# A change to a kernel

A Trainium2 kernel in raw Bass. Each change is traced through the code before it is run; then its result is given, and at the end why.

## The inputs

From the reference program:

~~~python
D_MODEL = 1024
BATCH = 1
SEQ = 256
DEPTH = 2
DEC_BATCH = 8
DEC_SEQ = 1
PAST_LEN = 2048
PAGE_SIZE = 128
N_HEADS = 8
HEAD_K = D_MODEL // N_HEADS
HEAD_V = D_MODEL // N_HEADS
CHUNK = 32
CONV_W = 3
D_FF = 7 * D_MODEL // 2
N_EXPERTS = 8
TOP_K = 2
N_EVEN = (DEPTH + 1) // 2
N_ODD = DEPTH // 2
EPS = 1e-6
kernel_name = "hgrn2_shortconv_moe_hybrid_step"
F32 = jnp.float32
_drawn_inputs = setup_inputs
def setup_inputs(seed: int = 0) -> dict:
    key = jax.random.key(seed)
    ks = jax.random.split(key, 20)
    n = lambda k, s, sc: jax.random.normal(k, s, F32) * sc
    D = D_MODEL
    return {
        "x_prompt": n(ks[0], (BATCH, SEQ, D), 1.0),
        "x_sample": n(ks[1], (DEC_BATCH, DEC_SEQ, D), 1.0),
        "state_hgrn": n(ks[2], (DEC_BATCH, N_EVEN, N_HEADS, HEAD_K, HEAD_V), 0.5),
        "state_conv": n(ks[3], (DEC_BATCH, N_ODD, CONV_W - 1, D), 1.0),
        "norm_mix": 1.0 + n(ks[4], (DEPTH, D), 0.02),
        "norm_ffn": 1.0 + n(ks[5], (DEPTH, D), 0.02),
        "norm_final": 1.0 + n(ks[6], (D,), 0.02),
        "hgrn_w_in": n(ks[7], (N_EVEN, D, 4 * D), D ** -0.5),
        "hgrn_lb": n(ks[8], (DEPTH + 1, D), 0.1),
        "hgrn_g_norm": 1.0 + n(ks[9], (N_EVEN, D), 0.02),
        "hgrn_w_out": n(ks[10], (N_EVEN, D, D), D ** -0.5),
        "conv_w_in": n(ks[11], (N_ODD, D, 3 * D), D ** -0.5),
        "conv_w": n(ks[12], (N_ODD, CONV_W, D), CONV_W ** -0.5),
        "conv_w_out": n(ks[13], (N_ODD, D, D), D ** -0.5),
        "ffn_w1": n(ks[14], (N_EVEN, D, D_FF), D ** -0.5),
        "ffn_w3": n(ks[15], (N_EVEN, D, D_FF), D ** -0.5),
        "ffn_w2": n(ks[16], (N_EVEN, D_FF, D), D_FF ** -0.5),
        "moe_router": n(ks[17], (N_ODD, D, N_EXPERTS), D ** -0.5),
        "moe_w1": n(ks[18], (N_ODD, N_EXPERTS, D, D_FF), D ** -0.5),
        "moe_w3": n(jax.random.fold_in(ks[19], 0), (N_ODD, N_EXPERTS, D, D_FF), D ** -0.5),
        "moe_w2": n(jax.random.fold_in(ks[19], 1), (N_ODD, N_EXPERTS, D_FF, D), D_FF ** -0.5),
    }
def setup_inputs(seed=0):
    import zlib
    import numpy as np
    out = dict(_drawn_inputs(seed))
    spreads = {}
    factors = {}
    for name, (base, spread) in spreads.items():
        noise = np.random.default_rng([zlib.crc32(name.encode()), seed]).standard_normal(out[name].shape)
        drawn = base * np.exp(spread * noise) if base else spread * noise
        out[name] = __import__('jax').numpy.asarray(drawn.astype(out[name].dtype))
    for name, factor in factors.items():
        out[name] = (out[name] * factor).astype(out[name].dtype)
    return out
~~~

## The kernel

This version passes the check below. Parts that the changes do not touch are left out, as marked.

~~~python
from contextlib import ExitStack
import concourse.bass as bass
from concourse import mybir
ALU = mybir.AluOpType
ACT = mybir.ActivationFunctionType
AX = mybir.AxisListType
F32 = mybir.dt.float32
F32R = mybir.dt.float32r
BF16 = mybir.dt.bfloat16
I32 = mybir.dt.int32
P = 128
EPS = 1e-6
RAW = 3
SPLIT = 3
AHEAD = 2
def build(nc, x_prompt, x_sample, state_hgrn, state_conv, norm_mix, norm_ffn, norm_final,
          hgrn_w_in, hgrn_lb, hgrn_g_norm, hgrn_w_out, conv_w_in, conv_w, conv_w_out,
          ffn_w1, ffn_w3, ffn_w2, moe_router, moe_w1, moe_w3, moe_w2,
          y_prompt, y_sample, hgrn_prompt, hgrn_sample, conv_prompt, conv_sample):
    D = x_prompt.shape[2]
    TP = x_prompt.shape[1]
    B = x_sample.shape[0]
    T = TP + B
    DT = D // P
    BLK = TP // P
    TT = BLK + 1
    CH = 32
    CPB = P // CH
    NC = TP // CH
    FF = ffn_w1.shape[2]
    FW = 512
    FB = FF // FW
    E = moe_router.shape[2]
    CW = 4096
    PW = CW // 2
    rows = [P] * BLK + [B]
    C_IN, C_OUT = 0, 8
    C_FFN = C_OUT + 2
    C_CIN = C_FFN + 3 * FB
    C_COUT = C_CIN + 6
    C_MOE = C_COUT + 2
    JOB = 3 * FB
    assert C_MOE % RAW == 0 and JOB % RAW == 0 and C_FFN * 2 + 4 == 24
    def kp(w):
        return w.rearrange("(k p) n -> p k n", p=P)
    with ExitStack() as ctx:
        top = [(nc.sbuf_base + 63) // 64 * 64]
        def at(name, shape, dt, offset):
            return nc.alloc_sbuf_tensor_at(name, shape, dt, offset=offset)
        def size(shape, dt):
            n = 2 if dt == BF16 else 4
            for s in shape[1:]:
                n *= s
            return (n + 31) // 32 * 32
        def keep(name, shape, dt=F32):
            t = at(name, shape, dt, top[0])
            top[0] += size(shape, dt)
            return t
        raw = keep("raw", [P, RAW, CW])
        whi = keep("whi", [P, SPLIT, PW], F32R)
        wlo = keep("wlo", [P, SPLIT, PW], F32R)
        xT = keep("xT", [P, DT, T])
# ... lines 63 to 65 left out
        ident = keep("ident", [P, P])
        ones = keep("ones", [P, P])
        causal = keep("causal", [P, P])
        before = keep("before", [P, P])
        iota = keep("iota", [P, P])
        VN = {"mix0": 0, "mix1": 8, "ffn0": 16, "ffn1": 24, "final": 32, "lb0": 40, "lb1": 48,
              "lb2": 56, "gn": 64, "cw0": 72, "cw1": 80, "cw2": 88}
        NV = 96
# ... lines 74 to 80 left out
        def region(offset, *specs):
            out = []
            for name, shape, dt in specs:
                out.append(at(name, shape, dt, offset))
                offset += size(shape, dt)
                assert offset <= nc.sbuf_usable_end, (name, offset)
            return out, offset
# ... lines 88 to 108 left out
        UE = 2 + TP + 3 * B
# ... lines 110 to 113 left out
        (xtok, xgh, xgl, pm, pw, pwt, hs, hx, hth, htl, ysb, zero), o = region(
            R0, ("xtok", [P, TT, D], F32), ("xgh", [P, DT, P], F32R), ("xgl", [P, DT, P], F32R),
            ("pm", [P, TT, P], F32), ("pw", [P, TT, P], F32), ("pwt", [P, T], F32),
            ("hs", [P, FW], F32), ("hx", [P, FW], F32), ("hth", [P, 4, P], F32R),
            ("htl", [P, 4, P], F32R), ("ysb", [P, D], F32), ("zero", [P, FW], BF16))
        NS = 3 * E
        (lg, tk, oh1, oh2, sel, wt, iote, valid, ptab, cnt, flag), o = region(
            o, ("lg", [P, TT, E], F32), ("tk", [P, 10, TT], F32), ("oh1", [P, TT, E], F32),
            ("oh2", [P, TT, E], F32), ("sel", [P, TT, E], F32), ("wt", [P, TT, E], F32),
            ("iote", [P, E], F32), ("valid", [P, TT], F32), ("ptab", [P, TT, NS], F32),
            ("cnt", [P, E], F32), ("flag", [P, NS + 8], I32))
        assert o <= N0
        (yrows,), _ = region(R0 + 45000 // 64 * 64, ("yrows", [P, TT, D], F32))
        Q = [ctx.enter_context(nc.psum_tensor(f"Q{i}", [P, 4, 512], F32)) for i in range(2)]
        sems = {}
        def sem(name):
            if name not in sems:
                sems[name] = ctx.enter_context(nc.semaphore(name))
            return sems[name]
# ... lines 133 to 139 left out
        def quad(name):
            return Q[place[name][0]]
        def ss_bank(which):
            return Q[0][:, 3, :] if which == "final" else quad("ss_" + which)[:, 0, :]
        def quad_free(name):
            return sem(f"quad_free{place[name][0]}")
        def before_quad(eng, name):
            _, nth = place[name]
            if nth:
                eng.wait_ge(quad_free(name), 2 * nth)
        def let_go(name):
            return quad_free(name)
        raw_loaded = [sem(f"raw_loaded{i}") for i in range(RAW)]
        hi_done, lo_done, used = sem("hi_done"), sem("lo_done"), sem("pieces_used")
        block = ctx.enter_context(nc.Block())
        def out_state(sp, h):
            sp.wait_ge(sem("state_new"), h + 1)
            sp.wait_ge(sem("state_read"), h + 1)
            sp.dma_start(hgrn_sample[:, 0, h].rearrange("b k v -> k b v"), st[:, h % 2, :, :]
                         ).then_inc(sem("state_out"), 16)
        def jobs(eng, job):
            with eng.Fori(0, E) as e:
                job(e, e, e)
            eng.wait_ge(sem("flags"), 1)
            more = eng.value_load(flag[0:1, NS:NS + 1], min_val=0, max_val=1)
            with eng.If(more > 0):
                count = eng.alloc_register("jobs_done")
                eng.reg_mov(count, E)
                with eng.Fori(1, 3) as c:
                    with eng.Fori(0, E) as e:
                        col = c * E + e
                        here = eng.value_load(flag[0:1, bass.ds(col, 1)], min_val=0, max_val=1)
                        with eng.If(here > 0):
                            k = eng.snap(count, min_val=E, max_val=3 * E)
                            job(k, e, col)
                            eng.reg_add(count, count, 1)
                            eng.nop()
                        eng.end_ifs()
                        eng.nop()
            eng.end_ifs()
        def turn_x(t_, t, rows):
            r = rows[t]
            for d in range(DT):
                mm = t_.transpose(quad(f"xt{t}")[0:r, d // 4, P * (d % 4):P * (d % 4 + 1)],
                                  xn[:, d, P * t:P * t + r], ident[:, :])
            return mm
        @block.sync
        def _(sp):
            def chunk(n, src, slot=None):
                if slot is None:
                    slot = n % RAW
                if not isinstance(n, int) or n >= RAW:
                    sp.wait_ge(lo_done, n * 2 - (2 * RAW - 2))
                k, w = src.shape[1], src.shape[2]
                dst = raw[:, slot, :].rearrange("p (k w) -> p k w", k=k)
                sp.dma_start(dst, src).then_inc(raw_loaded[slot], 16)
# ... lines 196 to 213 left out
            for h in range(DT):
                if h == 0:
                    sp.wait_ge(sem("q2_ready"), 1)
                if h >= 2:
                    sp.wait_ge(sem("state_out"), 16 * (h - 1))
                sp.dma_start(st[:, h % 2, :, :], state_hgrn[:, 0, h].rearrange("b k v -> k b v")
                             ).then_inc(sem(f"state_in{h % 2}"), 16)
# ... lines 221 to 234 left out
            def expert(w, e, k0, kn):
                tiles = w.shape[2] // P
                return w[0].rearrange("e (k p) n -> p (e k) n", p=P)[:, bass.ds(e * tiles + k0, kn), :]
            def job(k, e, col):
                n = k * JOB + C_MOE
                chunk(n, expert(moe_w1, e, 0, DT)[:, :, 0:FW], 0)
                chunk(n + 1, expert(moe_w3, e, 0, DT)[:, :, 0:FW], 1)
                with sp.Fori(0, FB - 1) as i:
                    m = n + i * 3 + 2
                    cols = bass.ds(i * FW + FW, FW)
                    chunk(m, expert(moe_w1, e, 0, DT)[:, :, cols], 2)
                    chunk(m + 1, expert(moe_w3, e, 0, DT)[:, :, cols], 0)
                    chunk(m + 2, expert(moe_w2, e, i * 4, 4), 1)
                chunk(n + (JOB - 1), expert(moe_w2, e, 4 * (FB - 1), 4), 2)
            jobs(sp, job)
            sp.wait_ge(sem("y_rows"), 2)
            sp.dma_start(y_prompt[0].rearrange("(b p) d -> p b d", p=P), yrows[:, 0:BLK, :]
                         ).then_inc(sem("stored"), 16)
            sp.dma_start(y_sample[:, 0, :], yrows[0:B, BLK, :]).then_inc(sem("stored"), 16)
            sp.wait_ge(sem("stored"), 32)
            sp.wait_ge(sem("state_out"), 16 * DT)
            sp.wait_ge(sem("prompt_state_out"), 32)
            sp.wait_ge(sem("conv_out"), 48)
        @block.gpsimd
        def _(pool):
            g = nc.gpsimd
            made = sem("pool_made")
            g.memset(ident[:, :], 0.0).then_inc(made, 1)
            g.memset(ones[:, :], 1.0).then_inc(made, 1)
            g.memset(causal[:, :], 1.0).then_inc(made, 1)
            g.memset(before[:, :], 1.0).then_inc(made, 1)
            g.memset(eps[:, :], EPS).then_inc(made, 1)
            g.iota(iota[:, :], [[1, P]], base=0, channel_multiplier=0,
                   allow_small_or_imprecise_dtypes=True).then_inc(made, 1)
            pool.wait_ge(made, 6)
            g.affine_select(out=ident[:, :], in_=ident[:, :], compare_op=ALU.not_equal, fill=1.0,
# ... lines 271 to 291 left out
        def _(act):
            a = nc.scalar
            emitted = [0]
            def hi(p, slot, half, buf):
                n3 = (p // 2) // RAW + 1 if isinstance(p, int) else None
                if n3 is not None:
                    act.wait_ge(raw_loaded[slot], 16 * n3)
                    if p >= SPLIT:
                        act.wait_ge(used, p - SPLIT + 1)
                a.activation(whi[:, buf, :], raw[:, slot, PW * half:PW * (half + 1)],
                             ACT.Copy).then_inc(hi_done, 1)
            def split_to(p):
                while emitted[0] < p:
                    q = emitted[0]
                    hi(q, (q // 2) % RAW, q % 2, q % SPLIT)
                    emitted[0] += 1
            def step(p):
                split_to(p + 1 + AHEAD)
                act.wait_ge(used, p + 1)
            def norm(which, split):
                act.wait_ge(sem("x_ready_" + which), 1)
                for j in range(2):
                    a.activation(sq[:, 4 * j:4 * j + 4, :], xT[:, 4 * j:4 * j + 4, :], ACT.Square
                                 ).then_inc(sem("sq_" + which), 1)
                act.wait_ge(sem("ss_done_" + which), 1)
                a.activation(rs[:, :], ss_bank(which)[:, 0:T], ACT.Sqrt, bias=eps[:, :],
                             scale=1.0 / D).then_inc(sem("rs_" + which), 1)
                if split:
                    for j in range(2):
                        act.wait_ge(sem("xn_" + which), 4 * j + 4)
                        a.activation(xh[:, 4 * j:4 * j + 4, :], xn[:, 4 * j:4 * j + 4, :], ACT.Copy
                                     ).then_inc(sem("xh_" + which), 1)
# ... lines 324 to 393 left out
            def ffn_silu(b, p):
                act.wait_ge(used, p)
                if not isinstance(b, int) or b >= 1:
                    act.wait_ge(sem("fx_ready"), b)
                a.activation(fs[:, :, :], Q[0][:, :, 0:T], ACT.Silu).then_inc(sem("fs_ready"), 1)
            def ffn_high(b, w2_used):
                act.wait_ge(sem("fx_ready"), b + 1)
                if w2_used is not None:
                    act.wait_ge(used, w2_used)
                a.activation(fh[:, :, :], fx[:, :, :], ACT.Copy).then_inc(sem("fh_ready"), 1)
            def hi_rel(base, reg):
                n = base // 2
                act.wait_ge(raw_loaded[n % RAW], (reg + (n // RAW + 1)) * 16)
                act.wait_ge(used, reg * 6 + (base - SPLIT + 1))
                a.activation(whi[:, base % SPLIT, :],
                             raw[:, n % RAW, PW * (base % 2):PW * (base % 2 + 1)],
                             ACT.Copy).then_inc(hi_done, 1)
# ... lines 411 to 455 left out
            a.activation(xtok[:, 0, :].rearrange("p (j n) -> p j n", j=2), quad("xt0")[:, 0:2, :],
                         ACT.Copy).then_inc(sem("xtok_act"), 1)
            act.wait_ge(sem("xtok_act"), 1)
            act.sem_inc(let_go("xt0"), 2)
            act.wait_ge(sem("xt_turned"), 3)
            a.activation(xtok[0:B, 2, :].rearrange("p (j n) -> p j n", j=2), quad("xt2")[0:B, 0:2, :],
                         ACT.Copy).then_inc(sem("xtok_act"), 1)
            M0 = 2 * C_MOE
            def job(k, e, col):
                pk = k * (2 * JOB) + M0
                def hi_m(q, reg=None):
                    n = q // 2
                    loads = k * (JOB // RAW) + (n // RAW + C_MOE // RAW + 1)
                    free = pk + (q - SPLIT + 1)
                    if reg is not None:
                        loads, free = loads + reg, free + reg * 6
                    act.wait_ge(raw_loaded[n % RAW], loads * 16)
                    act.wait_ge(used, free)
                    a.activation(whi[:, q % SPLIT, :],
                                 raw[:, n % RAW, PW * (q % 2):PW * (q % 2 + 1)],
                                 ACT.Copy).then_inc(hi_done, 1)
                def silu(nth, last):
                    act.wait_ge(used, last)
                    act.wait_ge(sem("hx_ready"), nth + 1)
                    a.activation(hs[:, :], Q[0][:, 0, :], ACT.Silu).then_inc(sem("hs_ready"), 1)
                def high(nth, w2_used):
                    act.wait_ge(sem("h_turned"), nth + 1)
                    act.wait_ge(used, w2_used)
                    a.activation(hth[:, :, :].rearrange("p a s -> p (a s)"), Q[0][:, 2, :], ACT.Copy
                                 ).then_inc(sem("hth_ready"), 1)
                kb = k * FB
                hi_m(0)
                hi_m(1)
                act.wait_ge(sem("xg_mm"), k + 1)
                a.activation(xgh[:, :, :].rearrange("p (j d) s -> p j (d s)", j=2), Q[1][:, 2:4, :],
                             ACT.Copy).then_inc(sem("xgh_ready"), 1)
                act.wait_ge(sem("pwt_mm"), k + 1)
                a.activation(pwt[:, :], Q[0][:, 3, 0:T], ACT.Copy).then_inc(sem("pwt_ready"), 1)
                hi_m(2)
                hi_m(3)
                silu(kb, pk + 2)
                hi_m(4)
                hi_m(5)
                with act.Fori(0, FB - 1) as i:
                    hi_m(6, i)
                    hi_m(7, i)
                    silu(kb + i + 1, pk + i * 6 + 6)
                    high(kb + i, pk + i * 6 + 4)
                    hi_m(8, i)
                    hi_m(9, i)
                    hi_m(10, i)
                    hi_m(11, i)
                high(kb + FB - 1, pk + 6 * (FB - 1) + 4)
                act.wait_ge(used, pk + 2 * JOB)
                a.activation(ysb[:, 0:512], Q[1][:, 0, :], ACT.Copy).then_inc(sem("y_act"), 1)
            jobs(act, job)
            norm("final", False)
            act.wait_ge(sem("y_turned"), 1)
            a.activation(yrows[:, 0, :].rearrange("p (j n) -> p j n", j=2), Q[1][:, 0:2, :],
                         ACT.Copy).then_inc(sem("y_row0"), 1)
            act.wait_ge(sem("y_turned"), 3)
            a.activation(yrows[0:B, 2, :].rearrange("p (j n) -> p j n", j=2), Q[0][0:B, 0:2, :],
                         ACT.Copy).then_inc(sem("y_rows"), 1)
            act.wait_ge(sem("y_row0"), 1)
        @block.vector
        def _(dve):
# ... lines 522 to 524 left out
            def then(ins):
                chained[0] += 1
                ins.then_inc(sem("dve_chain"), 1)
                dve.wait_ge(sem("dve_chain"), chained[0])
            def lo_ins(slot, half, buf):
                v.tensor_tensor(wlo[:, buf, :], raw[:, slot, PW * half:PW * (half + 1)],
                                whi[:, buf, :].bitcast(F32), ALU.subtract).then_inc(lo_done, 1)
            def split_to(p):
                while emitted[0] < p:
                    q = emitted[0]
                    dve.wait_ge(hi_done, q + 1)
                    lo_ins((q // 2) % RAW, q % 2, q % SPLIT)
                    emitted[0] += 1
            def step(p):
                split_to(p + 1 + AHEAD)
                dve.wait_ge(used, p + 1)
            def vec(name, d):
                return vecs[:, VN[name] + d:VN[name] + d + 1]
            def norm(which, split, gain):
                dve.wait_ge(sem("rs_" + which), 1)
                if which != "final":
                    dve.sem_inc(let_go("ss_" + which), 2)
                then(v.reciprocal(rstd[:, :], rs[:, :]))
                for d in range(DT):
                    v.scalar_tensor_tensor(out=xn[:, d, :], in0=xT[:, d, :], scalar=vec(gain, d),
                                           in1=rstd[:, :], op0=ALU.mult, op1=ALU.mult
                                           ).then_inc(sem("xn_" + which), 1)
                if split:
                    for j in range(2):
                        dve.wait_ge(sem("xh_" + which), j + 1)
                        v.tensor_tensor(xl[:, 4 * j:4 * j + 4, :], xn[:, 4 * j:4 * j + 4, :],
                                        xh[:, 4 * j:4 * j + 4, :].bitcast(F32), ALU.subtract
                                        ).then_inc(sem("xl_" + which), 1)
# ... lines 558 to 611 left out
            def chunks(t, c0, c1):
                return t[:, :, CH * c0:CH * c1].rearrange("p h (c t) -> p h c t", t=CH)
# ... lines 614 to 691 left out
            def add_quad(name, c, p):
                step(p)
                step(p + 1)
                then(v.tensor_tensor(xT[:, 4 * c:4 * c + 4, :], xT[:, 4 * c:4 * c + 4, :],
                                     quad(name)[:, :, 0:T], ALU.add))
                dve.sem_inc(let_go(name), 2)
# ... lines 698 to 703 left out
            def lo_rel(base, reg):
                n = base // 2
                dve.wait_ge(hi_done, reg * 6 + (base + 1))
                lo_ins(n % RAW, base % 2, base % SPLIT)
            def ffn_mul(b, last):
                dve.wait_ge(used, last)
                dve.wait_ge(sem("fs_ready"), b + 1)
                if not isinstance(b, int) or b >= 1:
                    dve.wait_ge(sem("fl_ready"), b)
                v.tensor_tensor(fx[:, :, :], fs[:, :, :], Q[1][:, :, 0:T], ALU.mult
                                ).then_inc(sem("fx_ready"), 1)
            def ffn_low(b):
                dve.wait_ge(sem("fh_ready"), b + 1)
                v.tensor_tensor(fl[:, :, :], fx[:, :, :], fh[:, :, :].bitcast(F32), ALU.subtract
                                ).then_inc(sem("fl_ready"), 1)
            def ffn_add(b, j, last):
                if j == 0:
                    dve.wait_ge(sem("w2_half"), b + 1)
                else:
                    dve.wait_ge(used, last)
                v.tensor_tensor(xT[:, 4 * j:4 * j + 4, :], xT[:, 4 * j:4 * j + 4, :],
                                Q[j][:, :, 0:T], ALU.add).then_inc(sem("x_added"), 1)
# ... lines 726 to 812 left out
            def bc(t):
                return t.unsqueeze(2).to_broadcast([P, TT, E])
# ... lines 815 to 857 left out
            dve.sem_inc(sem("hx_ready"), 1)
            dve.sem_inc(sem("y_dve"), 1)
            dve.sem_inc(sem("x_scattered"), DT)
            dve.sem_inc(sem("flags"), 1)
            dve.sem_inc(sem("moe_ready"), 1)
            M0 = 2 * C_MOE
            def job(k, e, col):
                pk = k * (2 * JOB) + M0
                def lo_m(q, reg=None):
                    n = q // 2
                    w = pk + (q + 1)
                    dve.wait_ge(hi_done, w if reg is None else w + reg * 6)
                    lo_ins(n % RAW, q % 2, q % SPLIT)
                def mul(nth, last):
                    dve.wait_ge(used, last)
                    dve.wait_ge(sem("hs_ready"), nth + 1)
                    v.tensor_tensor(hx[:, :], hs[:, :], Q[0][:, 1, :], ALU.mult
                                    ).then_inc(sem("hx_ready"), 1)
                def low(nth):
                    dve.wait_ge(sem("hth_ready"), nth + 1)
                    v.tensor_tensor(htl[:, :, :].rearrange("p a s -> p (a s)"), Q[0][:, 2, :],
                                    hth[:, :, :].rearrange("p a s -> p (a s)").bitcast(F32),
                                    ALU.subtract).then_inc(sem("htl_ready"), 1)
                kb = k * FB
                for t in range(TT):
                    r = rows[t]
                    v.tensor_scalar(pm[0:r, t, :], iota[0:r, :], ptab[0:r, t, bass.ds(col, 1)],
                                    None, ALU.is_equal).then_inc(sem("pm_ready"), 1)
                for t in range(TT):
                    r = rows[t]
                    v.tensor_scalar(pw[0:r, t, :], iota[0:r, :], ptab[0:r, t, bass.ds(col, 1)],
                                    wt[0:r, t, bass.ds(e, 1)], ALU.is_equal, ALU.mult
                                    ).then_inc(sem("pm_ready"), 1)
                lo_m(0)
                lo_m(1)
                dve.wait_ge(sem("xgh_ready"), k + 1)
                v.tensor_tensor(xgl[:, :, :].rearrange("p (j d) s -> p j (d s)", j=2),
                                Q[1][:, 2:4, :],
                                xgh[:, :, :].rearrange("p (j d) s -> p j (d s)", j=2).bitcast(F32),
                                ALU.subtract).then_inc(sem("xgl_ready"), 1)
                lo_m(2)
                lo_m(3)
                lo_m(4)
                lo_m(5)
                mul(kb, pk + 4)
                with dve.Fori(0, FB - 1) as i:
                    lo_m(6, i)
                    lo_m(7, i)
                    low(kb + i)
                    lo_m(8, i)
                    lo_m(9, i)
                    mul(kb + i + 1, pk + i * 6 + 8)
                    lo_m(10, i)
                    lo_m(11, i)
                low(kb + FB - 1)
                dve.wait_ge(used, pk + 2 * JOB)
                v.tensor_copy(ysb[:, 512:1024], Q[1][:, 1, :]).then_inc(sem("y_dve"), 1)
                for d in range(DT):
                    dve.wait_ge(sem("scatter_mm"), k * DT + (d + 1))
                    v.tensor_tensor(xT[:, d, :], xT[:, d, :], Q[1][:, 2 + d % 2, 0:T], ALU.add
                                    ).then_inc(sem("x_scattered"), 1)
                dve.wait_ge(sem("x_scattered"), k * DT + 2 * DT)
            jobs(dve, job)
            dve.sem_inc(sem("x_ready_final"), 1)
# ... lines 922 to 929 left out
        def _(pe):
# ... lines 931 to 948 left out
            def sum_squares(which):
                if which != "final":
                    before_quad(pe, "ss_" + which)
                out = ss_bank(which)[:, 0:T]
                for j in range(2):
                    pe.wait_ge(sem("sq_" + which), j + 1)
                    for d in range(4 * j, 4 * j + 4):
                        mm = t_.matmul(out, ones[:, :], sq[:, d, :], start=(d == 0),
                                       stop=(d == DT - 1))
                mm.then_inc(sem("ss_done_" + which), 1)
            def three(out, w, lo, wslice, xhi, xlo, start, stop, **kw):
                t_.matmul(out, w[wslice], xhi, start=start, stop=False, **kw)
                t_.matmul(out, w[wslice], xlo, start=False, stop=False, **kw)
                return t_.matmul(out, lo[wslice], xhi, start=False, stop=stop, **kw)
# ... lines 963 to 1131 left out
            for t in range(2):
                before_quad(pe, f"xt{t}")
                turn_x(t_, t, rows).then_inc(sem("xt_turned"), 1)
            pe.wait_ge(sem("sel_ready"), 1)
            before_quad(pe, "rank")
# ... lines 1137 to 1144 left out
            before_quad(pe, "xt2")
            turn_x(t_, 2, rows).then_inc(sem("xt_turned"), 1)
            pe.wait_ge(sem("moe_ready"), 1)
            pe.wait_ge(sem("xtok_act"), 2)
            M0 = 2 * C_MOE
            def job(k, e, col):
                pk = k * (2 * JOB) + M0
                def piece(q, reg):
                    pe.wait_ge(lo_done, pk + (q + 1) if reg is None else pk + reg * 6 + (q + 1))
                def up_m(bank, q, reg):
                    for half in range(2):
                        piece(q + half, reg)
                        buf = (q + half) % SPLIT
                        for c in range(4):
                            kt = 4 * half + c
                            w = slice(FW * c, FW * (c + 1))
                            out = Q[0][:, bank, :]
                            t_.matmul(out, xgh[:, kt, :], whi[:, buf, w], start=(kt == 0), stop=False)
                            t_.matmul(out, xgh[:, kt, :], wlo[:, buf, w], start=False, stop=False)
                            mm = t_.matmul(out, xgl[:, kt, :], whi[:, buf, w], start=False,
                                           stop=(kt == DT - 1))
                        mm.then_inc(used, 1)
                def turn(nth):
                    pe.wait_ge(sem("hx_ready"), nth + 2)
                    for c in range(4):
                        mm = t_.transpose(Q[0][:, 2, P * c:P * (c + 1)], hx[:, P * c:P * (c + 1)],
                                          ident[:, :])
                    mm.then_inc(sem("h_turned"), 1)
                def down_m(nth, q, reg, last):
                    pe.wait_ge(sem("htl_ready"), nth + 1)
                    for half in range(2):
                        piece(q + half, reg)
                        buf = (q + half) % SPLIT
                        for c in range(2):
                            f = 2 * half + c
                            for j in range(2):
                                w = slice(D * c + 512 * j, D * c + 512 * (j + 1))
                                out = Q[1][:, j, :]
                                for lhs, rhs in ((hth, whi), (hth, wlo), (htl, whi)):
                                    mm = t_.matmul(out, lhs[:, f, :], rhs[:, buf, w], start=False,
                                                   stop=(last and f == 3 and lhs is htl),
                                                   skip_group_check=True)
                        mm.then_inc(used, 1)
                kb = k * FB
                pe.wait_ge(sem("pm_ready"), k * (2 * TT) + TT)
                pe.wait_ge(sem("x_scattered"), k * DT + DT)
                for d in range(DT):
                    for t in range(TT):
                        r = rows[t]
                        mm = t_.matmul(Q[1][:, 2 + d // 4, P * (d % 4):P * (d % 4 + 1)],
                                       xtok[0:r, t, P * d:P * (d + 1)], pm[0:r, t, :],
                                       start=(t == 0), stop=(t == TT - 1))
                mm.then_inc(sem("xg_mm"), 1)
                pe.wait_ge(sem("pm_ready"), k * (2 * TT) + 2 * TT)
                for t in range(TT):
                    r = rows[t]
                    mm = t_.transpose(Q[0][:, 3, P * t:P * t + r], pw[0:r, t, :], ident[0:r, 0:r])
                mm.then_inc(sem("pwt_mm"), 1)
                pe.wait_ge(sem("y_dve"), k + 1)
                for j in range(2):
                    t_.matmul(Q[1][:, j, :], zero[:, 0:P], zero[:, :], start=True, stop=False,
                              skip_group_check=True)
                pe.wait_ge(sem("xgl_ready"), k + 1)
                up_m(0, 0, None)
                up_m(1, 2, None)
                with pe.Fori(0, FB - 1) as i:
                    pe.wait_ge(sem("hs_ready"), kb + i + 1)
                    up_m(0, 4, i)
                    turn(kb + i)
                    up_m(1, 6, i)
                    down_m(kb + i, 8, i, False)
                turn(kb + FB - 1)
                down_m(kb + FB - 1, 4 + 6 * (FB - 1), None, True)
                pe.wait_ge(sem("y_act"), k + 1)
                pe.wait_ge(sem("y_dve"), k + 2)
                pe.wait_ge(sem("pwt_ready"), k + 1)
                for d in range(DT):
                    if d >= 2:
                        pe.wait_ge(sem("x_scattered"), k * DT + (DT + d - 1))
                    t_.matmul(Q[1][:, 2 + d % 2, 0:T], ysb[:, P * d:P * (d + 1)], pwt[:, :],
                              start=True, stop=True).then_inc(sem("scatter_mm"), 1)
            jobs(pe, job)
# ... lines 1227 to 1234 left out
_INS = ["x_prompt", "x_sample", "state_hgrn", "state_conv", "norm_mix", "norm_ffn", "norm_final",
        "hgrn_w_in", "hgrn_lb", "hgrn_g_norm", "hgrn_w_out", "conv_w_in", "conv_w", "conv_w_out",
        "ffn_w1", "ffn_w3", "ffn_w2", "moe_router", "moe_w1", "moe_w3", "moe_w2"]
_OUTS = [(1, 256, 1024), (8, 1, 1024), (1, 1, 8, 128, 128), (8, 1, 8, 128, 128), (1, 1, 2, 1024),
         (8, 1, 2, 1024)]
def kernel(**inputs):
# ... lines 1241 to 1246 left out
    for name in _INS:
        a = _np.ascontiguousarray(inputs[name])
        arrays[f"in_{name}"] = a
        args.append(nc.dram_tensor(f"in_{name}", a.shape, _mybir.dt.from_np(a.dtype), kind="ExternalInput").ap())
    for i, shape in enumerate(_OUTS):
        args.append(nc.dram_tensor(f"out_{i}", shape, _mybir.dt.float32, kind="ExternalOutput").ap())
# ... lines 1253 to 1256 left out
~~~

## The check

Each version is built for the chip and then run in the instruction-level simulator with its race detector on. The run must end, and the outputs must be finite and agree with the reference within bounds. A version can fail by a data race, a semaphore race, a deadlock, NaN or inf, wrong values, a read of memory that it has not written, or a refusal by the build. The simulator fills memory that was never written with NaN and refuses most reads of bytes that still belong to an earlier tile.

## Change 1, to the kernel above

~~~diff
--- before.py
+++ after.py
@@ -157,10 +157,11 @@
             sp.wait_ge(sem("state_read"), h + 1)
             sp.dma_start(hgrn_sample[:, 0, h].rearrange("b k v -> k b v"), st[:, h % 2, :, :]
                          ).then_inc(sem("state_out"), 16)
-        def jobs(eng, job):
-            with eng.Fori(0, E) as e:
-                job(e, e, e)
-            eng.wait_ge(sem("flags"), 1)
+        def jobs(eng, head, body):
+            head(0, 0, 0)
+            with eng.Fori(0, E - 1) as e:
+                body(e, e, e, True)
+            body(E - 1, E - 1, E - 1, False)
             more = eng.value_load(flag[0:1, NS:NS + 1], min_val=0, max_val=1)
             with eng.If(more > 0):
                 count = eng.alloc_register("jobs_done")
@@ -171,7 +172,8 @@
                         here = eng.value_load(flag[0:1, bass.ds(col, 1)], min_val=0, max_val=1)
                         with eng.If(here > 0):
                             k = eng.snap(count, min_val=E, max_val=3 * E)
-                            job(k, e, col)
+                            head(k, e, col)
+                            body(k, e, col, False)
                             eng.reg_add(count, count, 1)
                             eng.nop()
                         eng.end_ifs()
@@ -235,7 +237,9 @@
             def expert(w, e, k0, kn):
                 tiles = w.shape[2] // P
                 return w[0].rearrange("e (k p) n -> p (e k) n", p=P)[:, bass.ds(e * tiles + k0, kn), :]
-            def job(k, e, col):
+            def head(k, e, col):
+                pass
+            def body(k, e, col, ahead):
                 n = k * JOB + C_MOE
                 chunk(n, expert(moe_w1, e, 0, DT)[:, :, 0:FW], 0)
                 chunk(n + 1, expert(moe_w3, e, 0, DT)[:, :, 0:FW], 1)
@@ -246,7 +250,10 @@
                     chunk(m + 1, expert(moe_w3, e, 0, DT)[:, :, cols], 0)
                     chunk(m + 2, expert(moe_w2, e, i * 4, 4), 1)
                 chunk(n + (JOB - 1), expert(moe_w2, e, 4 * (FB - 1), 4), 2)
-            jobs(sp, job)
+                if not isinstance(k, int):
+                    return
+                sp.wait_ge(sem("flags"), 1)
+            jobs(sp, head, body)
             sp.wait_ge(sem("y_rows"), 2)
             sp.dma_start(y_prompt[0].rearrange("(b p) d -> p b d", p=P), yrows[:, 0:BLK, :]
                          ).then_inc(sem("stored"), 16)
@@ -461,54 +468,68 @@
             a.activation(xtok[0:B, 2, :].rearrange("p (j n) -> p j n", j=2), quad("xt2")[0:B, 0:2, :],
                          ACT.Copy).then_inc(sem("xtok_act"), 1)
             M0 = 2 * C_MOE
-            def job(k, e, col):
+            act.wait_ge(sem("moe_ready"), 1)
+            def hi_m(k, q, reg=None):
+                n = q // 2
+                loads = k * (JOB // RAW) + (n // RAW + C_MOE // RAW + 1)
+                free = k * (2 * JOB) + (M0 + q - SPLIT + 1)
+                if reg is not None:
+                    loads, free = loads + reg, free + reg * 6
+                act.wait_ge(raw_loaded[n % RAW], loads * 16)
+                act.wait_ge(used, free)
+                a.activation(whi[:, q % SPLIT, :],
+                             raw[:, n % RAW, PW * (q % 2):PW * (q % 2 + 1)],
+                             ACT.Copy).then_inc(hi_done, 1)
+            def silu(nth, last):
+                act.wait_ge(used, last)
+                act.wait_ge(sem("hx_ready"), nth + 1)
+                a.activation(hs[:, :], Q[0][:, 0, :], ACT.Silu).then_inc(sem("hs_ready"), 1)
+            def gathered(k):
+                act.wait_ge(sem("xg_mm"), k + 1)
+                act.wait_ge(used, k * (2 * JOB) + (M0 - 2))
+                a.activation(xgh[:, :, :].rearrange("p (j d) s -> p j (d s)", j=2), Q[1][:, 2:4, :],
+                             ACT.Copy).then_inc(sem("xgh_ready"), 1)
+            def head(k, e, col):
+                hi_m(k, 0)
+                hi_m(k, 1)
+                gathered(k)
+                hi_m(k, 2)
+                hi_m(k, 3)
+                silu(k * FB, k * (2 * JOB) + (M0 + 2))
+            def body(k, e, col, ahead):
                 pk = k * (2 * JOB) + M0
-                def hi_m(q, reg=None):
-                    n = q // 2
-                    loads = k * (JOB // RAW) + (n // RAW + C_MOE // RAW + 1)
-                    free = pk + (q - SPLIT + 1)
-                    if reg is not None:
-                        loads, free = loads + reg, free + reg * 6
-                    act.wait_ge(raw_loaded[n % RAW], loads * 16)
-                    act.wait_ge(used, free)
-                    a.activation(whi[:, q % SPLIT, :],
-                                 raw[:, n % RAW, PW * (q % 2):PW * (q % 2 + 1)],
-                                 ACT.Copy).then_inc(hi_done, 1)
-                def silu(nth, last):
-                    act.wait_ge(used, last)
-                    act.wait_ge(sem("hx_ready"), nth + 1)
-                    a.activation(hs[:, :], Q[0][:, 0, :], ACT.Silu).then_inc(sem("hs_ready"), 1)
                 def high(nth, w2_used):
                     act.wait_ge(sem("h_turned"), nth + 1)
                     act.wait_ge(used, w2_used)
                     a.activation(hth[:, :, :].rearrange("p a s -> p (a s)"), Q[0][:, 2, :], ACT.Copy
                                  ).then_inc(sem("hth_ready"), 1)
                 kb = k * FB
-                hi_m(0)
-                hi_m(1)
-                act.wait_ge(sem("xg_mm"), k + 1)
-                a.activation(xgh[:, :, :].rearrange("p (j d) s -> p j (d s)", j=2), Q[1][:, 2:4, :],
-                             ACT.Copy).then_inc(sem("xgh_ready"), 1)
+                hi_m(k, 4)
                 act.wait_ge(sem("pwt_mm"), k + 1)
+                act.wait_ge(sem("scatter_mm"), k * DT + DT)
                 a.activation(pwt[:, :], Q[0][:, 3, 0:T], ACT.Copy).then_inc(sem("pwt_ready"), 1)
-                hi_m(2)
-                hi_m(3)
-                silu(kb, pk + 2)
-                hi_m(4)
-                hi_m(5)
+                hi_m(k, 5)
                 with act.Fori(0, FB - 1) as i:
-                    hi_m(6, i)
-                    hi_m(7, i)
+                    hi_m(k, 6, i)
+                    hi_m(k, 7, i)
                     silu(kb + i + 1, pk + i * 6 + 6)
                     high(kb + i, pk + i * 6 + 4)
-                    hi_m(8, i)
-                    hi_m(9, i)
-                    hi_m(10, i)
-                    hi_m(11, i)
-                high(kb + FB - 1, pk + 6 * (FB - 1) + 4)
+                    hi_m(k, 8, i)
+                    hi_m(k, 9, i)
+                    hi_m(k, 10, i)
+                    hi_m(k, 11, i)
+                high(kb + (FB - 1), pk + (6 * (FB - 1) + 4))
+                if ahead:
+                    hi_m(k + 1, 0)
+                    gathered(k + 1)
+                    hi_m(k + 1, 1)
                 act.wait_ge(used, pk + 2 * JOB)
                 a.activation(ysb[:, 0:512], Q[1][:, 0, :], ACT.Copy).then_inc(sem("y_act"), 1)
-            jobs(act, job)
+                if ahead:
+                    hi_m(k + 1, 2)
+                    hi_m(k + 1, 3)
+                    silu((k + 1) * FB, pk + (2 * JOB + 2))
+            jobs(act, head, body)
             norm("final", False)
             act.wait_ge(sem("y_turned"), 1)
             a.activation(yrows[:, 0, :].rearrange("p (j n) -> p j n", j=2), Q[1][:, 0:2, :],
@@ -858,16 +879,45 @@
             dve.sem_inc(sem("hx_ready"), 1)
             dve.sem_inc(sem("y_dve"), 1)
             dve.sem_inc(sem("x_scattered"), DT)
+            dve.sem_inc(sem("scatter_mm"), DT)
             dve.sem_inc(sem("flags"), 1)
             dve.sem_inc(sem("moe_ready"), 1)
             M0 = 2 * C_MOE
-            def job(k, e, col):
+            def lo_m(k, q, reg=None):
+                n = q // 2
+                w = k * (2 * JOB) + (M0 + q + 1)
+                dve.wait_ge(hi_done, w if reg is None else w + reg * 6)
+                lo_ins(n % RAW, q % 2, q % SPLIT)
+            def places(k, e, col):
+                for t in range(TT):
+                    r = rows[t]
+                    v.tensor_scalar(pm[0:r, t, :], iota[0:r, :], ptab[0:r, t, bass.ds(col, 1)],
+                                    None, ALU.is_equal).then_inc(sem("pm_ready"), 1)
+                for t in range(TT):
+                    r = rows[t]
+                    v.tensor_scalar(pw[0:r, t, :], iota[0:r, :], ptab[0:r, t, bass.ds(col, 1)],
+                                    wt[0:r, t, bass.ds(e, 1)], ALU.is_equal, ALU.mult
+                                    ).then_inc(sem("pm_ready"), 1)
+            def gathered(k):
+                dve.wait_ge(sem("xgh_ready"), k + 1)
+                v.tensor_tensor(xgl[:, :, :].rearrange("p (j d) s -> p j (d s)", j=2),
+                                Q[1][:, 2:4, :],
+                                xgh[:, :, :].rearrange("p (j d) s -> p j (d s)", j=2).bitcast(F32),
+                                ALU.subtract).then_inc(sem("xgl_ready"), 1)
+            def scattered(k):
+                for d in range(DT):
+                    dve.wait_ge(sem("scatter_mm"), k * DT + (DT + d + 1))
+                    v.tensor_tensor(xT[:, d, :], xT[:, d, :], Q[1][:, 2 + d % 2, 0:T], ALU.add
+                                    ).then_inc(sem("x_scattered"), 1)
+            def head(k, e, col):
+                places(k, e, col)
+                lo_m(k, 0)
+                lo_m(k, 1)
+                gathered(k)
+                lo_m(k, 2)
+                lo_m(k, 3)
+            def body(k, e, col, ahead):
                 pk = k * (2 * JOB) + M0
-                def lo_m(q, reg=None):
-                    n = q // 2
-                    w = pk + (q + 1)
-                    dve.wait_ge(hi_done, w if reg is None else w + reg * 6)
-                    lo_ins(n % RAW, q % 2, q % SPLIT)
                 def mul(nth, last):
                     dve.wait_ge(used, last)
                     dve.wait_ge(sem("hs_ready"), nth + 1)
@@ -879,45 +929,34 @@
                                     hth[:, :, :].rearrange("p a s -> p (a s)").bitcast(F32),
                                     ALU.subtract).then_inc(sem("htl_ready"), 1)
                 kb = k * FB
-                for t in range(TT):
-                    r = rows[t]
-                    v.tensor_scalar(pm[0:r, t, :], iota[0:r, :], ptab[0:r, t, bass.ds(col, 1)],
-                                    None, ALU.is_equal).then_inc(sem("pm_ready"), 1)
-                for t in range(TT):
-                    r = rows[t]
-                    v.tensor_scalar(pw[0:r, t, :], iota[0:r, :], ptab[0:r, t, bass.ds(col, 1)],
-                                    wt[0:r, t, bass.ds(e, 1)], ALU.is_equal, ALU.mult
-                                    ).then_inc(sem("pm_ready"), 1)
-                lo_m(0)
-                lo_m(1)
-                dve.wait_ge(sem("xgh_ready"), k + 1)
-                v.tensor_tensor(xgl[:, :, :].rearrange("p (j d) s -> p j (d s)", j=2),
-                                Q[1][:, 2:4, :],
-                                xgh[:, :, :].rearrange("p (j d) s -> p j (d s)", j=2).bitcast(F32),
-                                ALU.subtract).then_inc(sem("xgl_ready"), 1)
-                lo_m(2)
-                lo_m(3)
-                lo_m(4)
-                lo_m(5)
+                lo_m(k, 4)
+                lo_m(k, 5)
                 mul(kb, pk + 4)
+                if ahead:
+                    dve.wait_ge(sem("pwt_mm"), k + 1)
+                    places(k + 1, e + 1, col + 1)
                 with dve.Fori(0, FB - 1) as i:
-                    lo_m(6, i)
-                    lo_m(7, i)
+                    lo_m(k, 6, i)
+                    lo_m(k, 7, i)
                     low(kb + i)
-                    lo_m(8, i)
-                    lo_m(9, i)
+                    lo_m(k, 8, i)
+                    lo_m(k, 9, i)
                     mul(kb + i + 1, pk + i * 6 + 8)
-                    lo_m(10, i)
-                    lo_m(11, i)
-                low(kb + FB - 1)
+                    lo_m(k, 10, i)
+                    lo_m(k, 11, i)
+                low(kb + (FB - 1))
+                if ahead:
+                    lo_m(k + 1, 0)
+                    gathered(k + 1)
+                    lo_m(k + 1, 1)
                 dve.wait_ge(used, pk + 2 * JOB)
                 v.tensor_copy(ysb[:, 512:1024], Q[1][:, 1, :]).then_inc(sem("y_dve"), 1)
-                for d in range(DT):
-                    dve.wait_ge(sem("scatter_mm"), k * DT + (d + 1))
-                    v.tensor_tensor(xT[:, d, :], xT[:, d, :], Q[1][:, 2 + d % 2, 0:T], ALU.add
-                                    ).then_inc(sem("x_scattered"), 1)
+                if ahead:
+                    lo_m(k + 1, 2)
+                    lo_m(k + 1, 3)
+                scattered(k)
                 dve.wait_ge(sem("x_scattered"), k * DT + 2 * DT)
-            jobs(dve, job)
+            jobs(dve, head, body)
             dve.sem_inc(sem("x_ready_final"), 1)
             norm("final", False, "final")
             dve.wait_ge(sem("y_turned"), 2)
@@ -1147,45 +1186,23 @@
             pe.wait_ge(sem("moe_ready"), 1)
             pe.wait_ge(sem("xtok_act"), 2)
             M0 = 2 * C_MOE
-            def job(k, e, col):
-                pk = k * (2 * JOB) + M0
-                def piece(q, reg):
-                    pe.wait_ge(lo_done, pk + (q + 1) if reg is None else pk + reg * 6 + (q + 1))
-                def up_m(bank, q, reg):
-                    for half in range(2):
-                        piece(q + half, reg)
-                        buf = (q + half) % SPLIT
-                        for c in range(4):
-                            kt = 4 * half + c
-                            w = slice(FW * c, FW * (c + 1))
-                            out = Q[0][:, bank, :]
-                            t_.matmul(out, xgh[:, kt, :], whi[:, buf, w], start=(kt == 0), stop=False)
-                            t_.matmul(out, xgh[:, kt, :], wlo[:, buf, w], start=False, stop=False)
-                            mm = t_.matmul(out, xgl[:, kt, :], whi[:, buf, w], start=False,
-                                           stop=(kt == DT - 1))
-                        mm.then_inc(used, 1)
-                def turn(nth):
-                    pe.wait_ge(sem("hx_ready"), nth + 2)
+            def piece(k, q, reg):
+                w = k * (2 * JOB) + (M0 + q + 1)
+                pe.wait_ge(lo_done, w if reg is None else w + reg * 6)
+            def up_m(bank, k, q, reg):
+                for half in range(2):
+                    piece(k, q + half, reg)
+                    buf = (q + half) % SPLIT
                     for c in range(4):
-                        mm = t_.transpose(Q[0][:, 2, P * c:P * (c + 1)], hx[:, P * c:P * (c + 1)],
-                                          ident[:, :])
-                    mm.then_inc(sem("h_turned"), 1)
-                def down_m(nth, q, reg, last):
-                    pe.wait_ge(sem("htl_ready"), nth + 1)
-                    for half in range(2):
-                        piece(q + half, reg)
-                        buf = (q + half) % SPLIT
-                        for c in range(2):
-                            f = 2 * half + c
-                            for j in range(2):
-                                w = slice(D * c + 512 * j, D * c + 512 * (j + 1))
-                                out = Q[1][:, j, :]
-                                for lhs, rhs in ((hth, whi), (hth, wlo), (htl, whi)):
-                                    mm = t_.matmul(out, lhs[:, f, :], rhs[:, buf, w], start=False,
-                                                   stop=(last and f == 3 and lhs is htl),
-                                                   skip_group_check=True)
-                        mm.then_inc(used, 1)
-                kb = k * FB
+                        kt = 4 * half + c
+                        w = slice(FW * c, FW * (c + 1))
+                        out = Q[0][:, bank, :]
+                        t_.matmul(out, xgh[:, kt, :], whi[:, buf, w], start=(kt == 0), stop=False)
+                        t_.matmul(out, xgh[:, kt, :], wlo[:, buf, w], start=False, stop=False)
+                        mm = t_.matmul(out, xgl[:, kt, :], whi[:, buf, w], start=False,
+                                       stop=(kt == DT - 1))
+                    mm.then_inc(used, 1)
+            def gather(k):
                 pe.wait_ge(sem("pm_ready"), k * (2 * TT) + TT)
                 pe.wait_ge(sem("x_scattered"), k * DT + DT)
                 for d in range(DT):
@@ -1200,30 +1217,61 @@
                     r = rows[t]
                     mm = t_.transpose(Q[0][:, 3, P * t:P * t + r], pw[0:r, t, :], ident[0:r, 0:r])
                 mm.then_inc(sem("pwt_mm"), 1)
-                pe.wait_ge(sem("y_dve"), k + 1)
-                for j in range(2):
-                    t_.matmul(Q[1][:, j, :], zero[:, 0:P], zero[:, :], start=True, stop=False,
-                              skip_group_check=True)
-                pe.wait_ge(sem("xgl_ready"), k + 1)
-                up_m(0, 0, None)
-                up_m(1, 2, None)
-                with pe.Fori(0, FB - 1) as i:
-                    pe.wait_ge(sem("hs_ready"), kb + i + 1)
-                    up_m(0, 4, i)
-                    turn(kb + i)
-                    up_m(1, 6, i)
-                    down_m(kb + i, 8, i, False)
-                turn(kb + FB - 1)
-                down_m(kb + FB - 1, 4 + 6 * (FB - 1), None, True)
+            def scatter(k):
                 pe.wait_ge(sem("y_act"), k + 1)
                 pe.wait_ge(sem("y_dve"), k + 2)
-                pe.wait_ge(sem("pwt_ready"), k + 1)
                 for d in range(DT):
                     if d >= 2:
                         pe.wait_ge(sem("x_scattered"), k * DT + (DT + d - 1))
                     t_.matmul(Q[1][:, 2 + d % 2, 0:T], ysb[:, P * d:P * (d + 1)], pwt[:, :],
                               start=True, stop=True).then_inc(sem("scatter_mm"), 1)
-            jobs(pe, job)
+            def head(k, e, col):
+                gather(k)
+                pe.wait_ge(sem("xgl_ready"), k + 1)
+                up_m(0, k, 0, None)
+            def body(k, e, col, ahead):
+                def turn(nth):
+                    pe.wait_ge(sem("hx_ready"), nth + 2)
+                    for c in range(4):
+                        mm = t_.transpose(Q[0][:, 2, P * c:P * (c + 1)], hx[:, P * c:P * (c + 1)],
+                                          ident[:, :])
+                    mm.then_inc(sem("h_turned"), 1)
+                def down_m(nth, q, reg, last):
+                    pe.wait_ge(sem("htl_ready"), nth + 1)
+                    for half in range(2):
+                        piece(k, q + half, reg)
+                        buf = (q + half) % SPLIT
+                        for c in range(2):
+                            f = 2 * half + c
+                            for j in range(2):
+                                w = slice(D * c + 512 * j, D * c + 512 * (j + 1))
+                                out = Q[1][:, j, :]
+                                for lhs, rhs in ((hth, whi), (hth, wlo), (htl, whi)):
+                                    mm = t_.matmul(out, lhs[:, f, :], rhs[:, buf, w], start=False,
+                                                   stop=(last and f == 3 and lhs is htl),
+                                                   skip_group_check=True)
+                        mm.then_inc(used, 1)
+                kb = k * FB
+                up_m(1, k, 2, None)
+                for j in range(2):
+                    t_.matmul(Q[1][:, j, :], zero[:, 0:P], zero[:, :], start=True, stop=False,
+                              skip_group_check=True)
+                with pe.Fori(0, FB - 1) as i:
+                    pe.wait_ge(sem("hs_ready"), kb + i + 1)
+                    up_m(0, k, 4, i)
+                    turn(kb + i)
+                    up_m(1, k, 6, i)
+                    down_m(kb + i, 8, i, False)
+                turn(kb + (FB - 1))
+                if ahead:
+                    gather(k + 1)
+                down_m(kb + (FB - 1), 4 + 6 * (FB - 1), None, True)
+                if ahead:
+                    pe.wait_ge(sem("xgl_ready"), k + 2)
+                    up_m(0, k + 1, 0, None)
+                pe.wait_ge(sem("pwt_ready"), k + 1)
+                scatter(k)
+            jobs(pe, head, body)
             sum_squares("final")
             pe.wait_ge(sem("xn_final"), DT)
             for t, (q, bank) in enumerate(((1, 0), (1, 2), (0, 0))):
~~~

### Trace

1. Hunks in order.
- `jobs` takes `head, body`. It runs `head(0, 0, 0)`, then `Fori(0, E - 1)` with `ahead=True`, then `body(E - 1, ..., False)`. The shared `flags` wait is gone.
- The overflow path calls `head(k, e, col)` then `body(k, e, col, False)`.
- sync: empty `head`. `body` holds the loads, and waits `flags` only when `k` is a Python int.
- scalar: early `moe_ready` wait; `hi_m`, `silu`, `gathered` lifted out; `pwt` copy gated by `scatter_mm`; pieces 0 to 3, `xgh` and the first silu of job k+1 sit in the tail of job k.
- vector: `scatter_mm` seeded with DT; `places(k + 1, ...)` writes `pm`/`pw` early; `xgl` and `lo_m` of k+1 in the tail; `scattered` waits with a DT offset.
- tensor: `gather`, `scatter`, `head`, `body`. The gather of k+1 (Q[1] banks 2 and 3, Q[0] bank 3) stands between the last `turn` and the last `down_m`; `up_m` of k+1 stands before `scatter(k)`; the `y_dve` k+1 wait is gone.

2. Constants: DT = 8, TT = 3, E = 8, FB = 7, JOB = 21, 2*JOB = 42. C_FFN = 10, C_CIN = 31, C_COUT = 37, C_MOE = 39, M0 = 78.

3. Is the flag table still safe to load without the shared wait? On vector, `dve.sem_inc(sem("flags"), 1)` precedes `dve.sem_inc(sem("moe_ready"), 1)`. scalar now waits `moe_ready`, tensor already did, and sync waits `flags` in `body(7, ...)` because k is an int there. Vector wrote the table itself; its closing lines are left out. Nothing printed is lost for the other three.

4. Do the pieces keep one order? Tensor consumes 0,1 in `head`, 2,3 in `up_m(1, k, 2, None)`, then per i: 4,5 / 6,7 / 8,9. At i = 0 that ends at 9, at i = 3 at 27, at i = 5 at 39. The last `down_m` takes 4 + 36 = 40 and 41, and `up_m(0, k + 1, 0, None)` takes 42 and 43. Scalar emits 4,5, then 6..11 up to 36..41, then 0,1,2,3 of k+1. Vector's `lo_m` follows the same order. 42 % 3 = 0 and 78 % 3 = 0, so the slot indices agree across jobs.

5. Can `places(k + 1, ...)` overwrite `pm` while it is read? Vector waits `pwt_mm` ≥ k + 1. The last pwt transpose carries that increment and follows the gather matmuls; the tensor page states that matmuls complete in program order. Indices: e + 1 and col + 1 reach 7, inside `wt` (8 columns) and `ptab` (24). `pm_ready` after job 0's head is 6, after the early places 12; `gather(1)` wants 6 + 3 = 9, then 12. These counts can be met.

6. The zeroing matmuls on Q[1] banks 0 and 1 lost `pe.wait_ge(sem("y_dve"), k + 1)`. For k = 0 that count was the seed, placed before `moe_ready`, which tensor waits for. For k ≥ 1, `scatter(k - 1)` waits `y_act` ≥ k and `y_dve` ≥ k + 1 ahead of it. The evacuations are covered.

7. Can scalar overwrite `xgh` too soon? `gathered(1)` waits `used` ≥ 42 + 76 = 118 = M0 + 40. The last reader of the old `xgh` in job 0 is `up_m(1, k, 6, 5)`, pieces 36 and 37, finished at 116. Its Q[1] source banks 2,3 differ from banks 0,1 that the last `down_m` writes. No conflict there.

8. First trip through job 0. Tensor in `gather(0)`: `pm_ready` ≥ 3, and `x_scattered` ≥ 0*8 + 8 = 8, met by the seed `dve.sem_inc(sem("x_scattered"), DT)`. Scalar copies `xgh`, vector makes `xgl`, `up_m` runs, and silu passes on the seed of `hx_ready`. Scalar's `pwt` copy waits `scatter_mm` ≥ 8, met by the new seed. In the loop, `hs_ready` ≥ i + 1 comes from the head silu at i = 0 and from the loop silu afterwards. After i = 5, `used` stands at M0 + 40, and `turn(6)` waits `hx_ready` ≥ 8: one seed plus seven `mul`s. It passes.

9. What can meet the moved gather's wait? The next tensor lines are `if ahead: gather(k + 1)`, with `scatter(k)` last in `body`. With k = 0 the gather executes `pe.wait_ge(sem("x_scattered"), k * DT + DT)` with its argument 1, so the target is 1*8 + 8 = 16. The seed gives 8. The other printed increments are the eight in `scattered(0)`, the first behind `dve.wait_ge(sem("scatter_mm"), k * DT + (DT + d + 1))`, which is 9 at d = 0. `scatter_mm` holds only its seed of 8; the ninth increment comes from `scatter(0)`, which tensor issues after `gather(1)`.

10. Might omitted lines give `x_scattered` another 8? The printed accounting speaks against it: vector ends job k with `dve.wait_ge(sem("x_scattered"), k * DT + 2 * DT)`, 16 after job 0, exactly seed plus eight adds. The scatter waits `DT + d - 1` count from the same seed. Unlike `scatter_mm`, this semaphore received no new seed, and its gather target was not lowered.

11. Does another engine release tensor meanwhile? Scalar: `high(6, ...)` has `h_turned` 7 and `used` M0 + 40, so it runs; `hi_m(1, 0)` needs `used` ≥ 120 - 2 = 118, met; then `gathered(1)` waits `xg_mm` ≥ 2, which is in `gather(1)` behind the stuck wait. Vector: `low(6)` and `lo_m(1, 0)` run, then `gathered(1)` waits `xgh_ready` ≥ 2 from scalar. `scattered(0)` stands behind that. Sync blocks in turn on `lo_done` once its raw slots are full. Every engine is held by another.

12. Had it passed there, would the rest hold? The gather of k+1 writes Q[1] banks 2,3, whose previous reader is `scattered(k - 1)`, finished by vector's closing wait of that job. `up_m(0, k + 1, 0)` writes Q[0] bank 0 after the silu that `hx_ready` implies. Nothing earlier than step 9 was found to fail.

13. Weighing: the cycle tensor → `x_scattered` 16 → vector `scattered(0)` → `scatter_mm` 9 → tensor `scatter(0)`, placed after the waiting gather, does not depend on timing. It is met in the first pipelined job, before any output is stored. No race was found in the accesses ahead of it. The forecast is a hang at `gather(1)`.

Verdict before the run: it deadlocks (chance of passing: 3 in 100).

### Result

The version deadlocked.

~~~text
DeadlockException: Deadlock detected!
simulate(): machine quiescent with 41 timeline(s) still parked — deadlock:
  core 0 I-1108: parked on SemWait { wait: SyncWait { sync_type: semaphore, id: 183, ant_name: Some("xg_mm"), wait_mode: sem_ge_reg, wait_value: None, wait_reg: Some("Activation_tmp_1105") }, receive_overhead_ns: 4 }
  core 0 I-2291: parked on SemWait { wait: SyncWait { sync_type: semaphore, id: 184, ant_name: Some("xgh_ready"), wait_mode: sem_ge_reg, wait_value: None, wait_reg: Some("DVE_tmp_2288") }, receive_overhead_ns: 7 }
  core 0 I-317: parked on SemWait { wait: SyncWait { sync_type: semaphore, id: 104, ant_name: Some("lo_done"), wait_mode: sem_ge_reg, wait_value: None, wait_reg: Some("SP_tmp_314") }, receive_overhead_ns: 0 }
  core 0 I-5837: parked on SemWait { wait: SyncWait { sync_type: semaphore, id: 228, ant_name: Some("x_scattered"), wait_mode: sem_ge_reg, wait_value: None, wait_reg: Some("PE_tmp_5834") }, receive_overhead_ns: 29 }
[cut]
~~~

## Trying a fix

Step 9 found this fault: the `PE_tmp_5834` line is its `x_scattered` wait, while `xg_mm` and `xgh_ready` are step 11's consequences. The message is cut. The early gather must wait only through job k-1; `head` keeps its full target, so the caller supplies the count.

~~~diff
--- before.py
+++ after.py
@@ -1203,7 +1203,7 @@
                                        stop=(kt == DT - 1))
                     mm.then_inc(used, 1)
-            def gather(k):
+            def gather(k, scattered):
                 pe.wait_ge(sem("pm_ready"), k * (2 * TT) + TT)
-                pe.wait_ge(sem("x_scattered"), k * DT + DT)
+                pe.wait_ge(sem("x_scattered"), scattered)
                 for d in range(DT):
                     for t in range(TT):
@@ -1227,5 +1227,5 @@
                               start=True, stop=True).then_inc(sem("scatter_mm"), 1)
             def head(k, e, col):
-                gather(k)
+                gather(k, k * DT + DT)
                 pe.wait_ge(sem("xgl_ready"), k + 1)
                 up_m(0, k, 0, None)
@@ -1265,5 +1265,5 @@
                 turn(kb + (FB - 1))
                 if ahead:
-                    gather(k + 1)
+                    gather(k + 1, k * DT + DT)
                 down_m(kb + (FB - 1), 4 + 6 * (FB - 1), None, True)
                 if ahead:
~~~

`gather(1)` now waits for 8, which the seed meets; later ones wait for every add of job k-1. `scatter(k)` still follows `xgl_ready` at k + 2, so banks 2 and 3 are copied before reuse. The remaining risk is Q[0] bank 3: the early transposes rely on `hx_ready`, through the silus that follow the `pwt` copy on scalar, rather than on `pwt_ready`. That chain appears sound, and the other counts close. Chance of passing: 85 in 100.

The patched version passed the check.

The run confirms that the deadlock is gone, and the check found no second fault behind it; the patched version was not run on a chip. The patch cures the fault and gives up none of the overlap. No run isolates the forecast's reliance on `hx_ready` for Q[0] bank 3, and none tests the `head` and pipelined targets separately. The pass does not show whether the overflow path, where `head` runs with k of at least E, was taken.

## Why change 1 failed

The rule comes from the code: a wait cannot stand ahead of the only work that leads to its increments. Before the change each job's gather followed the previous job's scatter in tensor's order, so the wait could be met. A chip would hang too (not run); the Trainium skill's "Debugging Trainium Hangs" lists unsatisfiable semaphore waits as a cause.

The trace in hindsight. The forecast was right, and by the real cause. Step 9 decided it, and steps 9 and 11 together predicted all four printed parked waits. Step 13 has one false clause, "before any output is stored": ahead of `jobs`, sync waits `sem("state_out"), 16 * (h - 1)`, which is 96 at h = 7, so six `hgrn_sample` stores have already completed. Only `y_prompt` and `y_sample` are certainly still unstored. Step 10 inferred from printed counts that the omitted lines add no further 8 to `x_scattered`; the parked PE settles that. Step 12's account of the gather's bank reuse agrees with the pass of the patched version, whose pipelined gather waits only for the adds through the job before the current one. It holds for k ≥ 1: at k = 0 there is no `scattered(-1)`, and the previous readers are the two copies of `gathered(0)`, which tensor's `xgl_ready` wait in `head` covers. Step 3 left vector's omitted lines open. No second fault was named.

To carry over. When work for the next job is moved ahead of the tail of the current one on an engine, recompute each wait carried along with it, and check that none needs increments caused by the tail it now precedes. Before lowering or removing such a wait, find what orders the reuse of its buffer or bank on every path that calls it.
